# A change to a kernel

A Trainium2 kernel in Tile. Each change is traced through the code before it is run; then its result is given, and at the end why.

## The inputs

From the reference program:

~~~python
D_MODEL = 1024
BATCH = 1
SEQ = 256
DEPTH = 2
N_A_LAYERS = DEPTH // 2
N_B_LAYERS = DEPTH - N_A_LAYERS
EXPAND = 2
D_A = EXPAND * D_MODEL
POOL_WINDOWS = (2, 4, 8, 16)
N_POOL_GROUPS = len(POOL_WINDOWS)
POOL_GW = D_A // N_POOL_GROUPS
ATTN_PAIRS = ((128, 1), (512, 4), (2048, 16))
N_GROUPS = len(ATTN_PAIRS)
N_HEADS = 16
HEAD_DIM = D_MODEL // N_HEADS
D_B = N_HEADS * HEAD_DIM
BLK = 128
DN_ALPHA = (2 * DEPTH) ** 0.25
DN_BETA = (8 * DEPTH) ** -0.25
LN_EPS = 1e-5
NEG_INF = -1e30
GRID_W = 64
CTX_LEN = 256
HEAD_DIM_2 = 64
ROPE_THETA = 10000.0
ROPE_FREQS = HEAD_DIM_2 // 4
Q_BLOCK = 128
A_HEADS = 8
A_KV_HEADS = 2
B_HEADS = 4
B_V_DIM = 2 * HEAD_DIM_2
C_HEADS = 8
C_KV_HEADS = 2
C_WINDOW = 128
D_HEADS = 8
NA_ROWS = 8
NA_COLS = 16
EVEN_SPLITS = (A_HEADS * HEAD_DIM_2, A_KV_HEADS * HEAD_DIM_2, A_KV_HEADS * HEAD_DIM_2,
               2 * B_HEADS * HEAD_DIM_2, 2 * B_HEADS * HEAD_DIM_2, B_HEADS * B_V_DIM)
IN_WIDTH = sum(EVEN_SPLITS)
EPS = 1e-6
def setup_inputs(seed=0):
    out = dict(first_inputs(seed))
    for name, value in second_inputs(seed + 1).items():
        if name != "x":
            out[name + "_2"] = value
    return out
def setup_inputs(seed=0):
    import zlib
    import numpy as np
    out = dict(_drawn_inputs(seed))
    spreads = {}
    factors = {'scale_a': 3.795,
     'qk_norm_a_2': 8.0,
     'diff_subln_2': 6.116,
     'sink_c_2': 8.0,
     'rpb_d_2': 8.0}
    for name, (base, spread) in spreads.items():
        noise = np.random.default_rng([zlib.crc32(name.encode()), seed]).standard_normal(out[name].shape)
        drawn = base * np.exp(spread * noise) if base else spread * noise
        out[name] = __import__('jax').numpy.asarray(drawn.astype(out[name].dtype))
    for name, factor in factors.items():
        out[name] = (out[name] * factor).astype(out[name].dtype)
    return out
~~~

## The kernel

This version passes the check below. Parts that the changes do not touch are left out, as marked.

~~~python
import itertools
import numpy as np
import concourse.bass as bass
import concourse.tile as tile
from concourse import mybir
F32 = mybir.dt.float32
F32R = mybir.dt.float32r
AF = mybir.ActivationFunctionType
ALU = mybir.AluOpType
AX = mybir.AxisListType
PSUM = bass.MemoryType.PSUM
DRAM = bass.MemoryType.DRAM
ALPHA = 4.0 ** 0.25
DIL = ((128, 1), (512, 4), (2048, 16))
NEG = -1e30
LAM0 = 0.2
def host_constants():
    c = {}
    c["ident"] = np.eye(128, dtype=np.float32)
    t = np.arange(256)
    inv = np.stack([1.0 / np.minimum(t + 1, w) for w in (2, 4, 8, 16)]).astype(np.float32)
    c["inv_cnt"] = inv.reshape(1, 4, 256)
# ... lines 23 to 54 left out
def ahead(by):
    def deco(fn):
        def run(self, *a, **k):
            with self.tc.high_priority(by):
                return fn(self, *a, **k)
        return run
    return deco
class Kern:
    def __init__(self, tc, I, out, dbg=None):
        self.tc, self.nc, self.I, self.out = tc, tc.nc, I, out
        self.dbgo = dbg or {}
        self.clock = 0.0
        self.due = []
        self.sides = []
        self.budget = 0.0
        self.ratio = 0.0
        self.marks = set()
        self.mupto = 99
        self.nload = 0
        self.lo = "D"
    def dbg(self, name, ap):
        if name in self.dbgo:
            self.nc.gpsimd.dma_start(self.dbgo[name], ap)
    def defer(self, delay, fn):
        self.due.append((self.clock + delay, fn))
    def run_due(self, everything=False):
        while self.due and (everything or self.due[0][0] <= self.clock):
            _, fn = self.due.pop(0)
            fn()
    def tick(self, us):
        self.clock += us
        self.run_due()
        if self.sides:
            self.budget += us * self.ratio
            while self.budget > 0 and self.sides:
                self.step()
    def step(self):
        gen = self.sides.pop(0)
        try:
            self.budget -= next(gen)
            self.sides.append(gen)
        except StopIteration:
            pass
    def weave(self, gen, ratio, delay=0.0):
        if not self.sides:
            self.budget = 0.0
        self.sides.append(self.after_due(gen))
        self.ratio = ratio
        self.budget -= delay * ratio
    def after_due(self, gen):
        self.run_due(True)
        yield from gen
    def drain(self):
        while self.sides:
            self.step()
    def flush(self):
        self.run_due(True)
        self.drain()
    def stream(self, src):
        nc = self.nc
        k, c = src.shape[1], src.shape[2]
        n = k * c
        ws = self.wp.tile([128, 1024], F32, name="ws", tag="ws", bufs=4)
        nc.sync.dma_start(ws[:, :n].rearrange("p (k c) -> p k c", k=k), src)
        wh = self.wp.tile([128, 1024], F32R, name="wh", tag="wh", bufs=5)
        nc.scalar.copy(wh[:, :n], ws[:, :n])
        wl = self.wp.tile([128, 1024], F32R, name="wl", tag="wl", bufs=5)
        self.nload += 1
        if self.lo[self.nload % len(self.lo)] == "P":
            for i in range(0, n, 512):
                c = slice(i, i + 512)
                nc.gpsimd.tensor_tensor(wl[:, c], ws[:, c], wh[:, c].bitcast(F32), op=ALU.subtract)
        else:
            nc.vector.tensor_sub(wl[:, :n], ws[:, :n], wh[:, :n].bitcast(F32))
        return (wh[:, :n].rearrange("p (k c) -> p k c", k=k),
                wl[:, :n].rearrange("p (k c) -> p k c", k=k))
    def split(self, src, hi, lo):
        self.nc.scalar.copy(hi, src)
        self.nc.vector.tensor_sub(lo, src, hi.bitcast(F32))
    def fm(self, dt=F32R):
        return self.fmp.tile([128, 512], dt, name="fm", tag="fm")
    def fms(self, n, dt=F32R):
        return [self.fm(dt) for _ in range(n)]
    def ps(self, tag):
        return self.pp.tile([128, 512], F32, name="ps", tag="P", bufs=8)
    def t4(self):
        return self.tp.tile([128, 1024], F32, name="t4", tag="t4", bufs=2)
    def t2(self):
        return self.tp.tile([128, 512], F32, name="t2", tag="t2", bufs=5)
    def t1(self):
        return self.b2.tile([128, 256], F32, name="t1", tag="t1", bufs=4)
    def sm(self, n=8):
        return self.smp.tile([128, 8], F32, name="sm", tag="sm")[:, :n]
    def rstd(self, ss, scale, eps, extra=None):
        nc = self.nc
        n = ss.shape[-1]
        v = self.sm(n)
        if extra is None:
            nc.vector.tensor_scalar(v, ss, scale, eps, op0=ALU.mult, op1=ALU.add)
        else:
            nc.vector.tensor_scalar(v, ss, eps, extra, op0=ALU.add, op1=ALU.add)
        r = self.sm(n)
        with self.tc.high_priority(100):
            self.pow = nc.gpsimd.tensor_tensor(r, v, self.mhalf[:, :n], op=ALU.pow)
        return r
    def bcast_load(self, src):
        t = self.gbp.tile([128, 1024], F32, name="gb", tag="gb", bufs=2)
        self.nc.sync.dma_start(t, src.partition_broadcast(128))
        return t
    def mm3(self, ps, a, b, start, stop):
        nc = self.nc
        nc.tensor.matmul(ps, a[0], b[0], start=start, stop=False)
        nc.tensor.matmul(ps, a[0], b[1], start=False, stop=False)
        nc.tensor.matmul(ps, a[1], b[0], start=False, stop=stop)
# ... lines 169 to 197 left out
    def mods_loads(self, seq):
        nc = self.nc
        n = 0
        for l, run in seq:
            c0 = run[0] * 512
            for kt in range(8):
                rows = self.I["w_mod_2"][l, kt * 128:(kt + 1) * 128]
                tl = []
                for j in range(0, len(run), 2):
                    if n in self.mw:
                        t = self.b2.tile([128, 1024], F32, name="mw", tag="mw", bufs=2)
                        nc.sync.dma_start(t, rows[:, c0 + j * 512:c0 + j * 512 + 1024])
                        tl += [t[:, 0:512], t[:, 512:1024]]
                    else:
                        for m in (j, j + 1):
                            t = self.fm(F32)
                            nc.sync.dma_start(t, rows[:, c0 + m * 512:c0 + m * 512 + 512])
                            tl.append(t)
                n += 1
                self.mloaded = n
                yield tl
    def mfetch(self, n, upto=None):
        if upto is not None:
            self.mupto = upto
        for _ in range(n):
            if self.mloaded < self.mupto:
                self.mqueue.append(next(self.mload))
    def more(self, n):
        for _ in range(n):
            self.tick(next(self.M, 0.0))
    def mods(self, seq):
        nc, I = self.nc, self.I
        for l, run in seq:
            modc = self.modc[l]
            n = len(run)
            m = 32 * n
            c0 = run[0] * 512
            ps = self.ps("M")
            for kt in range(8):
                if not self.mqueue:
                    self.mqueue.append(next(self.mload))
                tl = self.mqueue.pop(0)
                for j in range(n):
                    nc.tensor.matmul(ps[32 * j:32 * j + 32, :], self.S[:, kt, :], tl[j],
                                     start=kt == 0, stop=kt == 7, tile_position=(0, 32 * j))
                self.mfetch(1)
                yield 0.94
            mr = self.fm(F32)
            nc.vector.tensor_copy(mr[:m], ps[:m])
            yield 0.0
            pt = self.ps("M")
            for k in range(4):
                nc.tensor.transpose(pt[:, k * 128:k * 128 + m], mr[:m, k * 128:(k + 1) * 128], self.ident[:m, :m])
            v = pt.rearrange("p (k j r) -> p r j k", k=4, j=4)[:, :, 0:n]
            bias = self.V2[:, l * 48 + run[0] * 4:l * 48 + (run[0] + n) * 4].rearrange("p (j k) -> p j k", j=n)
            for i in range(2):
                d = modc[:, i, run[0] * 4:(run[0] + n) * 4].rearrange("p (j k) -> p j k", j=n)
                nc.vector.tensor_add(d, v[:, i], bias)
            for which, cc, col, nrm in ((0, 2, 8, 0), (1, 8, 32, 2)):
                if cc in run:
                    for i in range(2):
                        nc.vector.scalar_tensor_tensor(self.ma[l][:, i, which], modc[:, i, col:col + 8], 1.0,
                                                       self.ncol(l, nrm), op0=ALU.add, op1=ALU.mult)
            for w, cc in ((0, 4), (1, 10)):
                if cc in run:
                    self.defer(6.0, lambda l=l, w=w, cc=cc: self.gate_rows(l, w, cc))
            yield 0.44
    def gate_rows(self, l, w, cc):
        nc = self.nc
        g = self.smp.tile([128, 16], F32, name="gc", tag="gc", bufs=1)
        c = 96 + l * 16 + w * 8
        nc.vector.tensor_mul(g.rearrange("p (i k) -> p i k", i=2), self.modc[l][:, :, cc * 4:cc * 4 + 8],
                             self.V2[:, c:c + 8].unsqueeze(1).to_broadcast([128, 2, 8]))
        ps = self.ps("M")
        nc.tensor.transpose(ps[:16, :128], g, self.ident)
        r = self.smp.tile([16, 128], F32, name="gr", tag="gr", bufs=1)
        nc.vector.tensor_copy(r, ps[:16, :128])
        nc.gpsimd.dma_start(self.gsc[l][w].rearrange("(r c) -> r c", c=128), r)
    def gate_tile(self, l, which, i):
        return self.bcast_load(self.gsc[l][which][i * 1024:i * 1024 + 1024])
    def ncol(self, l, n):
        o = {(0, 0): 32, (0, 2): 40, (1, 0): 48, (1, 2): 56}[(l, n)]
        return self.V[:, o:o + 8]
    def setup(self):
        nc, I = self.nc, self.I
        self.ident = self.cst.tile([128, 128], F32, name="ident")
        nc.sync.dma_start(self.ident, I["ident"])
        self.identr = self.cst.tile([128, 128], F32R, name="identr")
        nc.gpsimd.tensor_copy(self.identr, self.ident)
        self.xt = []
        for t in range(2):
            x = self.xtp.tile([128, 1024], F32, name="xt", tag="xt")
            nc.sync.dma_start(x, I["x"][0, t * 128:(t + 1) * 128])
            self.xt.append(x)
        rows = self.cst.tile([80, 128], F32, name="rows")
        r = 0
        for src in (I["scale_a"][0], I["ln_g"][0], I["ln_b"][0], I["norm_g_2"][0, 0], I["norm_g_2"][0, 2],
                    I["norm_g_2"][1, 0], I["norm_g_2"][1, 2], I["c_2"][0], I["c_ctx_2"]):
            n = src.shape[0] // 128
            nc.gpsimd.dma_start(rows[r:r + n], src.rearrange("(r c) -> r c", c=128))
            r += n
        rows2 = self.fm(F32)[:, 0:128]
        nc.gpsimd.dma_start(rows2[0:96], I["b_mod_2"].rearrange("l (r c) -> (l r) c", c=128))
        for l in range(2):
            for w in range(2):
                r = 96 + l * 16 + w * 8
                nc.gpsimd.dma_start(rows2[r:r + 8], I["norm_g_2"][l, 1 + 2 * w].rearrange("(r c) -> r c", c=128))
        self.mhalf = self.cst.tile([128, 8], F32, name="mhalf")
        nc.vector.memset(self.mhalf, -0.5)
        self.V = self.cst.tile([128, 80], F32, name="V")
        self.sch = self.cst.tile([128, 16], F32, name="sch")
        self.V2 = self.cst.tile([128, 128], F32, name="V2")
        self.S = self.cst.tile([128, 8, 32], F32, name="S")
        nc.vector.memset(self.S, 0.0)
        self.modc = [self.cst.tile([128, 2, 48], F32, name=f"modc{l}") for l in range(2)]
        self.ma = [self.cst.tile([128, 2, 2, 8], F32, name=f"ma{l}") for l in range(2)]
        self.gsc = [[self.dp.tile([2048], F32, name=f"gsc{l}{w}") for w in range(2)] for l in range(2)]
        def vectors():
            ps = self.ps("M")
            nc.tensor.transpose(ps[:, :80], rows, self.ident[:80, :80])
            nc.vector.tensor_copy(self.V, ps[:, :80])
            nc.vector.tensor_scalar_mul(self.sch, self.V[:, 0:16], 0.5)
            th = self.cst.tile([128, 16], F32, name="sth")
            cc = self.cst.tile([128, 16], F32, name="scc")
            nc.vector.tensor_scalar_mul(cc, self.V[:, 64:80], 0.5)
            nc.scalar.activation(th, self.V[:, 64:80], AF.Tanh, scale=0.5)
            for i in range(2):
                nc.vector.scalar_tensor_tensor(self.S[:, :, i], th[:, 8 * i:8 * i + 8], 1.0, cc[:, 8 * i:8 * i + 8],
                                               op0=ALU.add, op1=ALU.mult)
        def more_vectors():
            ps = self.ps("M")
            nc.tensor.transpose(ps[:, :128], rows2, self.ident)
            nc.vector.tensor_copy(self.V2, ps[:, :128])
        self.defer(3.0, vectors)
        self.defer(20.0, more_vectors)
    def tile_T(self, src, evac):
        pss = []
        for f4 in range(2):
            ps = self.ps("B")
            for f in range(4):
                c = (f4 * 4 + f) * 128
                self.nc.tensor.transpose(ps[:, f * 128:f * 128 + 128], src[:, c:c + 128], self.ident)
            pss.append(ps)
            if evac is not None:
                evac(f4, ps)
        return pss
    @staticmethod
    def by_residue(x, t=None):
        if t is None:
            return x.rearrange("p (c b a) -> p c b a", c=4, b=4)
        return x.rearrange("p (c b t a) -> p t a b c", c=4, b=4, t=2)[:, t]
# ... lines 349 to 368 left out
    def act256(hs, ls):
        def f(k):
            s = slice((k % 2) * 256, (k % 2) * 256 + 256)
            return hs[k // 2][:, s], ls[k // 2][:, s]
        return f
    @staticmethod
    def toks(act, t):
        return lambda k: tuple(x[:, t * 128:t * 128 + 128] for x in act(k))
    def layer_a(self):
        nc, I = self.nc, self.I
# ... lines 379 to 388 left out
        with self.tc.tile_pool(name="pa", bufs=1) as pa:
            inv = pa.tile([128, 4, 256], F32, name="inv")
            nc.gpsimd.dma_start(inv, I["inv_cnt"][0].partition_broadcast(128))
            NU = 4
            U = [pa.tile([128, 272], F32, name=f"u{i}") for i in range(NU)]
            W1 = [pa.tile([128, 272], F32, name=f"wa{i}") for i in range(2)]
            W2 = [pa.tile([128, 272], F32, name=f"wb{i}") for i in range(2)]
# ... lines 396 to 429 left out
            self.grp(pend, yh, yl)
        self.mfetch(4, 16)
        self.hh, self.hl = self.fms(4), self.fms(4)
        order = [g * 4 + i for g in (3, 2, 1, 0) for i in range(4)]
        ns, pw = self.out_norm(I["w_out_a"][0], order, self.act256(yh, yl), 0)
        def norm_T(t):
            self.tile_T(ns[t], self.hT_evac(self.act256(self.hh, self.hl), t, self.V[:, 16:24], self.V[:, 24:32], True))
            self.more((3, 1)[t])
        for t in range(2):
            norm_T(t)
# ... lines 440 to 443 left out
    def grp(self, p, yh, yl):
        nc, I = self.nc, self.I
        g, ph, pl, sgs = p
        act = self.act256(ph, pl)
        for fp in range(2):
            pss = self.up(I["w_grp_a"][0, g], fp * 256, act, 256, "BB", nk=4)
            for f in range(2):
                ft = g * 4 + fp * 2 + f
                s = slice(f * 256, f * 256 + 256)
                y = self.t1()
                nc.vector.scalar_tensor_tensor(y, pss[f], self.sch[:, ft:ft + 1], sgs[fp][:, s], op0=ALU.mult, op1=ALU.mult)
                self.split(y, yh[ft // 2][:, s], yl[ft // 2][:, s])
    def out_mm(self, w_src, order, act, lag, evac, before=None):
# ... lines 457 to 460 left out
        def mm(t, i, w, hfs=(0, 1)):
            a = self.toks(act, t)(order[i])
            for hf in hfs:
                self.mm3(pss[t][hf], a, tuple(x[:, 0, hf * 512:hf * 512 + 512] for x in w), i == 0, i == nk - 1)
            self.tick(0.65 * len(hfs))
# ... lines 466 to 481 left out
    def layer_norm(self, t, pss, gb=None):
        nc = self.nc
        r = self.t4()
        st = self.smp.tile([128, 2, 6], F32, name="st", tag="st")
# ... lines 486 to 505 left out
    def out_norm(self, w_src, order, act, l):
        nc, I = self.nc, self.I
        g = self.bcast_load(I["ln_g"][l])
        b = self.bcast_load(I["ln_b"][l])
        ns = []
        def ev(t, pss):
            ns.append(self.layer_norm(t, pss, (g, b) if l else None))
        self.out_mm(w_src, order, act, 4, ev)
        self.lng = (g, b)
        return ns, self.pow
    def layer_b(self):
# ... lines 517 to 544 left out
        with self.tc.tile_pool(name="pb", bufs=2) as pb:
            self.pb = pb
            self.dist = pb.tile([128, 2, 512], F32, name="dist", bufs=1)
            nc.gpsimd.dma_start(self.dist, I["dist"])
            for hp in range(8):
                kq = [[], []]
                for g in range(3):
# ... lines 552 to 563 left out
                    if hp < 5:
                        self.more(1)
                if hp == 5:
                    self.more(1)
                    self.mfetch(3, 24)
                self.drain()
                self.weave(self.attn1(hp, kq[1], kq[0], vt, mg[hp // 2][:, (hp % 2) * 256:(hp % 2) * 256 + 256]), 0.58)
            self.ratio = 0.6
            yh, yl = self.fms(4), self.fms(4)
# ... lines 573 to 586 left out
    def attn1(self, hp, q, k, vt, mg):
        nc = self.nc
        sbs = []
        for r in range(2):
            h = hp * 2 + r
            R = slice(64 * r, 64 * r + 64)
            sb = self.pb.tile([128, 2, 512], F32, name="sb")
            nm, ss, rs = self.sm(2), self.sm(2), self.sm(2)
            for qt in range(2):
                Q = slice(qt * 128, qt * 128 + 128)
# ... lines 597 to 635 left out
    def rms_tile(self, x):
        nc = self.nc
        n = self.t4()
        ss = self.sm(2)
        for hf in range(2):
            c = slice(hf * 512, hf * 512 + 512)
            nc.scalar.activation(n[:, c], x[hf], AF.Square, scale=1.0 / 32, accum_out=ss[:, hf:hf + 1])
        r = self.rstd(ss[:, 0:1], None, 1e-6, extra=ss[:, 1:2])
        for hf in range(2):
            c = slice(hf * 512, hf * 512 + 512)
            nc.vector.tensor_scalar_mul(n[:, c], x[hf], r)
        return n
    def norm_T(self, s, t, l, which, dst):
# ... lines 649 to 652 left out
        def f():
            g()
            g()
        def steps():
            ev = self.hT_evac(dst, t, a, b)
            pss = self.tile_T(n, None)
            yield
            for f4 in range(2):
                ev(f4, pss[f4])
            yield
        it = steps()
        g = lambda: next(it)
        f.half = g
        return f
    def rope(self, dst, src, nh, C, Sn):
        nc = self.nc
        a = self.t2()[:, :nh * 64]
        v = lambda x: x.rearrange("p (h d) -> p h d", h=nh)
        nc.vector.tensor_mul(v(a), v(src), C.unsqueeze(1).to_broadcast([128, nh, 64]))
        b = self.t2()[:, :nh * 64]
        w = lambda x: x.rearrange("p (h a f e) -> p h a f e", h=nh, a=2, f=2)
        s4 = Sn.rearrange("p (a f e) -> p a f e", a=2, f=2)
        for f in range(2):
# ... lines 676 to 693 left out
    def tables(self):
        nc, I, cst = self.nc, self.I, self.cst
        q = cst.tile([128, 128], F32, name="qkg")
# ... lines 697 to 700 left out
        for t in range(2):
            base = cst.tile([128, 128], F32, name=f"rope{t}")
# ... lines 703 to 705 left out
            for lst, g, nm in ((self.rq, self.gq, "q"), (self.rk, self.gk, "k")):
                tt = cst.tile([128, 128], F32, name=f"rope{nm}{t}")
                nc.gpsimd.tensor_tensor(tt[:, 0:64], C, g, op=ALU.mult)
                v = lambda x: x.rearrange("p (a f e) -> p a f e", a=2, f=2)
                for f in range(2):
                    nc.gpsimd.tensor_tensor(v(tt[:, 64:128])[:, :, f], v(Sn)[:, :, f], v(g)[:, :, 1 - f], op=ALU.mult)
                lst.append((tt[:, 0:64], tt[:, 64:128]))
        sub = cst.tile([128, 128], F32, name="subln")
# ... lines 714 to 725 left out
        self.lam = cst.tile([128, 1], F32, name="lam")
        nc.vector.tensor_scalar(self.lam, e[:, 0:1], e[:, 1:2], LAM0, op0=ALU.subtract, op1=ALU.add)
        self.cmask = cst.tile([128, 2, 128], F32, name="cmask")
        nc.sync.dma_start(self.cmask, I["cmask"])
        self.dm = cst.tile([128, 64], F32, name="dmask")
        nc.sync.dma_start(self.dm, I["dmask"])
        sk = cst.tile([128, 16], F32, name="sink")
# ... lines 733 to 735 left out
    def tmT(self, tms, nf, evac):
        nc = self.nc
        for f0 in range(0, nf, 2):
            m = min(2, nf - f0)
            ps = self.ps("B")
            for f in range(m):
                for t in range(2):
                    nc.tensor.transpose(ps[:, f * 256 + t * 128:f * 256 + t * 128 + 128],
                                        tms[t][:, (f0 + f) * 128:(f0 + f) * 128 + 128], self.ident)
            for f in range(m):
                evac(f0 + f, ps[:, f * 256:f * 256 + 256])
    def stack(self, n):
        q = self.t4().bitcast(F32R)
        v = q.rearrange("p (h s d) -> p h s d", h=8, s=2)
        self.split(n.rearrange("p (h d) -> p h d", h=8), v[:, :, 0], v[:, :, 1])
        return q
    def stackT(self, tms, dst):
        nc = self.nc
        for f in range(4):
            ps = self.ps("B")
            for r in range(2):
                for t in range(2):
                    nc.tensor.transpose(ps[:, r * 256 + t * 128:r * 256 + t * 128 + 128].bitcast(F32R),
                                        tms[t][:, (2 * f + r) * 128:(2 * f + r) * 128 + 128], self.identr)
            (nc.scalar.copy if f % 2 else nc.vector.tensor_copy)(dst[f], ps)
    def stack_q(self, p, scale):
        nc = self.nc
        q = self.fm()
        for r in range(2):
            R, O, c = slice(64 * r, 64 * r + 64), slice(64 - 64 * r, 128 - 64 * r), slice(r * 256, r * 256 + 256)
            nc.scalar.mul(q[R, c], p[R], scale)
            nc.vector.scalar_tensor_tensor(q[O, c], p[R], scale, q[R, c].bitcast(F32), op0=ALU.mult, op1=ALU.subtract)
        return q
    def stack_k(self, p):
        nc = self.nc
        kh, kl = self.fm(), self.fm()
        for r in range(2):
            R, O, c = slice(64 * r, 64 * r + 64), slice(64 - 64 * r, 128 - 64 * r), slice(r * 256, r * 256 + 256)
            nc.scalar.copy(kh[R, c], p[R])
            nc.vector.tensor_sub(kl[R, c], p[R], kh[R, c].bitcast(F32))
            for x in (kh, kl):
                nc.gpsimd.tensor_copy(x[O, c], x[R, c])
        return kh, kl
    def score2(self, ps, w, q, r, qt, k):
        c = slice(r * 256 + qt * 128, r * 256 + qt * 128 + 128)
        for i in range(2):
            self.nc.tensor.matmul(ps[:, :w], q[:, c], k[i][:, :w], start=i == 0, stop=i == 1)
    def split_T(self, dst, s):
        c = slice(s * 256, s * 256 + 256)
        return lambda f, ps: self.split(ps, dst[f][0][:, c], dst[f][1][:, c])
    def in_block(self, l, acts, c0, wd, sets, fin, before=None, ws=None):
        kk = 1024 // wd
# ... lines 788 to 791 left out
        before = dict(before or {})
# ... lines 793 to 809 left out
    def copy_T(self, dst, s):
        def f(ft, ps):
            (self.nc.scalar.copy if ft % 2 else self.nc.vector.tensor_copy)(dst[ft][:, s * 256:s * 256 + 256], ps)
        return f
    def soft(self, ps, n, sinkc=None, total=False):
# ... lines 815 to 819 left out
        e = self.b2.tile([128, 512], F32, name="e", tag="e", bufs=6)[:, :n]
# ... lines 821 to 832 left out
    def pT(self, e, nk, dst, qt):
        nc = self.nc
        ps = self.ps("B")
        for k in range(nk):
            nc.tensor.transpose(ps[:, k * 128:k * 128 + 128], e[:, k * 128:k * 128 + 128], self.ident)
        o = dst[:, :, qt * 128:qt * 128 + 128]
        nc.scalar.copy(o, ps[:, :nk * 128].rearrange("p (k q) -> p k q", k=nk))
    def attn_pairs(self, jobs, lag, mark=None, ready=lambda: True):
# ... lines 841 to 843 left out
        N = len(items)
        pv = []
        def do_pv(j):
            nk, score, v, vcol, dst, hook, sinks = jobs[j]
            o = self.ps("M")
            for k in range(nk):
                for r in range(2):
                    nc.tensor.matmul(o[64 * r:64 * r + 64, 0:256], v[k][:, vcol[r]:vcol[r] + 64], pts[j, r][:, k, :],
                                     start=k == 0, stop=k == nk - 1, tile_position=(0, 64 * r))
            self.split(o[:, :256], *dst())
        for n in range(N + lag + 1):
# ... lines 855 to 874 left out
            if 0 <= m < N:
                j, r, qt = items[m]
                nk = jobs[j][0]
                if qt == 0:
                    pts[j, r] = self.b2.tile([128, 4, 256], F32, name="pt", tag="pt", bufs=3)
# ... lines 880 to 883 left out
    def attn_diff(self, sets, qb, kb, v, osl, lag):
        nc = self.nc
        items = [(s, qt, j) for s in sets for qt in range(2) for j in range(4)]
        N = len(items)
# ... lines 888 to 890 left out
        def do_pv(m):
# ... lines 892 to 894 left out
                os_[s, qt] = self.ps("M")
# ... lines 896 to 900 left out
            if j == 3:
# ... lines 902 to 906 left out
                if qt == 1:
                    def fin(s=s):
                        self.tmT([obs[s, 0], obs[s, 1]], 4, lambda f, ps: self.split(ps, *osl(s)(4 + f)))
                        self.marks.add(("o", s))
                    fins.append((m + 5, fin))
        for n in range(N + lag + 2):
# ... lines 913 to 917 left out
            if n < N:
# ... lines 919 to 921 left out
                for m in range(2):
                    R = slice(64 * m, 64 * m + 64)
# ... lines 924 to 937 left out
            m = n - lag - 1
            if 0 <= m < N:
                do_pv(m)
                yield 0.22 * (2 + 2 * items[m][0])
            m = n - lag
            if 0 <= m < N:
                s, qt, j = items[m]
                nk = 2 + 2 * s
                pts[m] = self.t2().rearrange("p (k q) -> p k q", k=4)
                self.pT(st.pop(m), nk, pts[m][:, :nk], 0)
                yield nk * 0.11
    def residual(self, x, srcs, gb, out=None):
        nc = self.nc
        ss = self.sm(2)
        ts = [self.t2(), self.t2()]
        sq = self.t2()
        for hf in range(2):
            s = slice(hf * 512, hf * 512 + 512)
            nc.scalar.activation(sq, srcs[hf], AF.Square, scale=1.0 / 32, accum_out=ss[:, hf:hf + 1])
            nc.vector.tensor_mul(ts[hf], srcs[hf], gb[:, s])
        r = self.rstd(ss[:, 0:1], None, 1e-6, extra=ss[:, 1:2])
        for hf in range(2):
            nc.vector.scalar_tensor_tensor(x[hf], ts[hf], r, x[hf], op0=ALU.mult, op1=ALU.add)
            if out is not None:
                nc.sync.dma_start(out[:, hf * 512:hf * 512 + 512], x[hf])
    def joint_slots(self):
        return self.fms(8), self.fms(8)
    @staticmethod
    def half(joint, s):
        return lambda k: (joint[0][k][:, s * 256:s * 256 + 256], joint[1][k][:, s * 256:s * 256 + 256])
    def ctx_load(self, queue):
        tiles = [self.fms(2, F32) for _ in range(2)]
        for t in range(2):
            for hf in range(2):
                queue.dma_start(tiles[t][hf], self.I["ctx_2"][0, t * 128:(t + 1) * 128, hf * 512:hf * 512 + 512])
        return tiles
    def ctx_in(self):
        nc, I = self.nc, self.I
        self.X = {1: None, 0: self.ctx_load(nc.sync)}
        self.j0 = self.joint_slots()
        for t in range(2):
            self.defer(7.0 + 2 * t, self.norm_T(0, t, 0, 0, self.half(self.j0, 0)))
    def layer0(self):
        nc, I = self.nc, self.I
        self.X[1] = [(x[:, 0:512], x[:, 512:1024]) for x in self.xt]
        self.lo = "DP"
        acts = {s: self.half(self.j0, s) for s in (0, 1)}
        qa = [self.fms(4), self.fms(4)]
        ka = [self.fms(2) for _ in range(2)]
        va = self.fm(F32)
        qb = self.fms(4, F32)
        kb = self.fms(4, F32)
        vb = self.fms(4, F32)
        def raw(ps, scale=None):
            t = self.t2()[:, :ps.shape[-1]]
            if scale is None:
                nc.scalar.copy(t, ps)
            else:
                nc.scalar.mul(t, ps, scale)
            return t
        def fin_qa(s, pss):
            outs = []
            for t in range(2):
                n = self.t2()
                self.head_norm(n, pss[t], 8, 64)
                if s == 1:
                    self.rope(n, n, 8, *self.rq[t])
                else:
                    v = n.rearrange("p (h d) -> p h d", h=8)
                    nc.vector.tensor_mul(v, v, self.gq.unsqueeze(1).to_broadcast([128, 8, 64]))
                outs.append(self.stack(n))
            self.defer(10.0 if s else 8.0, lambda: self.stackT(outs, qa[s]))
        def fin_kv(s, pss):
            outs = []
            for t in range(2):
                nc.scalar.copy(va[:, (s * 2 + t) * 128:(s * 2 + t) * 128 + 128], pss[t][:, 128:256])
                n = self.t2()
                self.head_norm(n[:, 0:128], pss[t][:, 0:128], 2, 64)
                if s == 1:
                    self.rope(n[:, 0:128], n[:, 0:128], 2, *self.rk[t])
                else:
                    v = n[:, 0:128].rearrange("p (h d) -> p h d", h=2)
                    nc.vector.tensor_mul(v, v, self.gk.unsqueeze(1).to_broadcast([128, 2, 64]))
                self.dup(n)
                outs.append(n[:, 256:512])
            self.defer(8.0 if s else 5.0, lambda: self.tmT(outs, 2, self.split_T(ka, s)))
        def fin_b(dst, scale):
            def f(s, pss):
                outs = []
                for t in range(2):
                    n = raw(pss[t], scale)
                    if s == 1:
                        self.rope(n, n, 8, *self.rp[t])
                    outs.append(n)
                self.defer(6.0 if s else 2.0, lambda: self.tmT(outs, 4, self.copy_T(dst, s)))
            return f
        def fin_vb(s, pss):
            for t in range(2):
                (nc.scalar.copy if t else nc.vector.tensor_copy)(vb[s * 2 + t], pss[t])
        def x_in(t):
            f = self.norm_T(1, t, 0, 0, acts[1])
            def g():
                self.more((5, 3)[t])
                f()
            return g
        self.in_block(0, acts, 512, 256, (0, 1), fin_kv, {(1, t): x_in(t) for t in range(2)})
        for d in (4.0, 8.0):
            self.defer(d, lambda: self.more(1))
        self.lo = "DP"
        self.in_block(0, acts, 0, 512, (0, 1), fin_qa)
        self.lo = "D"
        o = {}
        def osl(s):
            c = slice(s * 256, s * 256 + 256)
            def f(k):
                if k not in o:
                    o[k] = (self.fm(), self.fm())
                return o[k][0][:, c], o[k][1][:, c]
            return f
        vav = [va[:, k * 128:k * 128 + 128] for k in range(4)]
        js = [(2 + 2 * s, lambda ps, r, qt, s=s, f=f: self.score2(ps, 256 + 256 * s, qa[s][f], r, qt, ka[f // 2]),
               vav, (f // 2 * 64, f // 2 * 64), lambda s=s, f=f: osl(s)(f), None, None)
              for f, s in ((0, 0), (1, 0), (0, 1), (1, 1), (2, 0), (3, 0), (2, 1), (3, 1))]
        self.weave(self.attn_pairs(js, 3, "a"), 0.85, 11.0)
        self.in_block(0, acts, 768, 512, (0, 1), fin_b(qb, 0.125))
        self.in_block(0, acts, 1280, 512, (0, 1), fin_b(kb, None))
        self.lo = "DP"
        wv = self.in_block(0, acts, 1792, 512, (0,), fin_vb)
        self.lo = "DDP"
        self.weave(self.attn_diff((0, 1), qb, kb, vb, osl, 2), 1.2)
        self.in_block(0, acts, 1792, 512, (1,), fin_vb, ws=wv)
        self.X[0] = self.ctx_load(nc.gpsimd)
        def fill(k):
            self.need_side(("o", 0) if k >= 4 else ("a", len(js) - 1))
        self.lo = "DDP"
        self.out_cols(0, osl, 0, fill)
        self.lo = "DP"
        self.j1 = self.joint_slots()
        for t in range(2):
            self.defer(11.0 + 2.0 * t, self.norm_T(0, t, 0, 1, self.half(self.j1, 0)))
        self.xT = []
        self.out_proj(0, osl, 1, lambda t: self.xT.append(self.norm_T(1, t, 0, 1, self.half(self.j1, 1))),
                      lambda k: self.need_side(("o", 1)) if k >= 4 else None)
        self.flush()
    def need_side(self, mark):
        while mark not in self.marks:
            self.step()
        return None
    def dup(self, n):
        v = n[:, 0:128].rearrange("p (h d) -> p h d", h=2)
        w = n[:, 256:512].rearrange("p (h r d) -> p h r d", h=2, r=2)
        for r in range(2):
            self.nc.gpsimd.tensor_copy(w[:, :, r], v)
    def out_cols(self, l, osl, s, fill):
        g = self.gate_tile(l, 0, 1 - s)
        pss = [[None, None], [None, None]]
        for k4, hf in ((0, 0), (0, 1), (4, 0), (4, 1)):
            src = self.I["w_out_2"][l, :, hf * 512:hf * 512 + 512].rearrange("(k p) c -> p k c", p=128)
            if k4 == 0:
                for t in range(2):
                    pss[t][hf] = self.ps("A")
            for k0 in (k4, k4 + 2):
                w = self.stream(src[:, k0:k0 + 2, :])
                fill(k0)
                for t in range(2):
                    for k in range(2):
                        a = self.toks(osl(s), t)(k0 + k)
                        self.mm3(pss[t][hf], a, tuple(x[:, k, :] for x in w), k0 + k == 0, k0 + k == 7)
                    self.tick(1.3)
            if k4 + hf == 4:
                for t in range(2):
                    c = self.fm(F32)
                    self.nc.scalar.copy(c, pss[t][0])
                    pss[t][0] = c
        for t in range(2):
            self.residual(self.X[s][t], pss[t], g)
    def out_proj(self, l, osl, s, then, before=None):
        g = []
        def ev(t, pss):
            if t == 0:
                g.append(self.gate_tile(l, 0, 1 - s))
            self.residual(self.X[s][t], pss, g[0])
            then(t)
        self.out_mm(self.I["w_out_2"][l], list(range(8)), osl(s), 4, ev, before)
    def mlp0(self):
        nc, I = self.nc, self.I
        joint = self.j1
        self.lo = "DP"
        ctx, x = slice(0, 256), slice(256, 512)
        xT = self.xT
        act = lambda k: (joint[0][k], joint[1][k])
        accs = [self.b2.tile([128, 1024], F32, name="acc", tag="acc", bufs=4) for _ in range(4)]
        def x_in():
            for f in xT:
                f()
        first = [(cols, fn, self.half(joint, s)) for s, cols, fn in ((0, ctx, None), (1, x, x_in))]
        for c in range(4):
            hh, hl = self.hidden(0, c, act, 512, first if c == 0 else None)
            if c == 0:
                self.lo = "D"
                self.mupto = 40
                self.weave(itertools.islice(self.M, 20), 0.06)
            for hf in range(2):
                pss = [self.ps("A") for _ in range(4)]
                src = I["w_mlp_out_2"][0, c * 1024:(c + 1) * 1024, hf * 512:hf * 512 + 512].rearrange("(k p) c -> p k c", p=128)
                last = c == 3 and hf == 1
                if last:
                    self.drain()
                    self.hs1 = {s: (self.fms(4), self.fms(4)) for s in (0, 1)}
                ws = []
                for k0 in range(0, 8, 2):
                    ws.append((k0, self.stream(src[:, k0:k0 + 2, :])))
                    if last and k0 < 6:
                        continue
                    for t in range(4):
                        for k0_, w in ws:
                            for k in range(2):
                                a = tuple(z[k0_ + k][:, t * 128:t * 128 + 128] for z in (hh, hl))
                                self.mm3(pss[t], a, tuple(z[:, k, :] for z in w), k0_ + k == 0, k0_ + k == 7)
                            self.tick(1.3)
                        if k0 == 6:
                            d = accs[t][:, hf * 512:hf * 512 + 512]
                            if c == 0:
                                nc.scalar.copy(d, pss[t])
                            else:
                                nc.vector.tensor_add(d, d, pss[t])
                            if last:
                                if t % 2 == 0:
                                    g = self.gate_tile(0, 1, 1 - t // 2)
                                a = accs[t]
                                self.residual(self.X[t // 2][t % 2], (a[:, 0:512], a[:, 512:1024]), g)
                                f = self.norm_T(t // 2, t % 2, 1, 0, self.act256(*self.hs1[t // 2]))
                                if t < 2:
                                    self.defer(9.0, f)
                                else:
                                    self.xT[t - 2] = f
                    ws = []
        self.flush()
    def hidden(self, l, c, act, ntok, first=None):
        nc = self.nc
        n = 8 if ntok == 512 else 4
        hh, hl = self.fms(n), self.fms(n)
        ft = 0
        while ft < 8:
            if first is not None and ft == 0:
                pss = self.up(self.I["w_mlp_in_2"][l], c * 1024, act, ntok, "BBBBB", parts=first)
            else:
                pss = self.up(self.I["w_mlp_in_2"][l], c * 1024 + ft * 128, act, ntok, "BB"[:8 - ft])
            for p in pss:
                if ntok == 512:
                    dh, dl = hh[ft], hl[ft]
                    r, q = self.t2(), self.t2()
                else:
                    s = slice((ft % 2) * 256, (ft % 2) * 256 + 256)
                    dh, dl = hh[ft // 2][:, s], hl[ft // 2][:, s]
                    r, q = self.t1(), self.t1()
                ft += 1
                nc.scalar.activation(r, p, AF.Relu)
                nc.vector.scalar_tensor_tensor(q, p, 0.0, r, op0=ALU.max, op1=ALU.mult)
                self.split(q, dh, dl)
        return hh, hl
    def mlp1(self):
        nc, I = self.nc, self.I
        act = self.act1
        self.lo = "D"
        for f in self.xT:
            f.half()
        pss = [[self.ps("A") for _ in range(2)] for _ in range(2)]
        both = [(t, hf) for t in range(2) for hf in range(2)]
        for c in range(4):
            hh, hl = self.hidden(1, c, act, 256)
            ha = self.act256(hh, hl)
            def mm(t, hf, k, w):
                kt = c * 8 + k
                self.mm3(pss[t][hf], self.toks(ha, t)(k), tuple(z[:, 0, hf * 512:hf * 512 + 512] for z in w),
                         kt == 0, kt == 31)
                self.tick(0.65)
            late = []
            for k in range(8):
                kt = c * 8 + k
                w = self.stream(I["w_mlp_out_2"][1, kt * 128:(kt + 1) * 128].rearrange("(k p) c -> p k c", p=128))
                if kt < 28:
                    for t, hf in both:
                        mm(t, hf, k, w)
                else:
                    late.append((k, w))
        g = self.gate_tile(1, 1, 0)
        for t, hf in both:
            for k, w in late:
                mm(t, hf, k, w)
            if hf == 1:
                self.residual(self.X[1][t], pss[t], g, self.out[0, t * 128:(t + 1) * 128])
    def bias_tiles(self):
        nc = self.nc
        T = self.T = [self.fm(F32)[:, 0:384] for _ in range(8)]
        for half in range(2):
            d0 = 5 - half
            for h in range(8):
                off = (h * 15 + d0) * 31 + 15
                src = self.toep[off:off + 64 * (self.toepW - 1)].rearrange("(q w) -> q w", w=self.toepW - 1)
                src = bass.AP(tensor=src.tensor, offset=src.offset, ap=[list(src.ap[0]), [31, 6], [1, 64]])
                nc.sync.dma_start(T[h][64 * half:64 * half + 64].rearrange("p (i c) -> p i c", i=6), src)
        for h in range(8):
            v = T[h].rearrange("p (i c) -> p i c", i=6)
            nc.gpsimd.tensor_tensor(v, v, self.dm.unsqueeze(1).to_broadcast([128, 6, 64]), op=ALU.add)
    def toeplitz(self):
        n = 8 * 15 * 31
        W = self.toepW = n + 64
        self.toep = self.dp.tile([64 * W + 4096], F32, name="toep")
        flat = self.I["rpb_d_2"][0].rearrange("h a b -> (h a b)")
        self.nc.gpsimd.dma_start(self.toep[0:64 * W].rearrange("(q w) -> q w", w=W)[:, 0:n], flat.partition_broadcast(64))
    def layer1(self):
        nc, I = self.nc, self.I
        acts = {s: self.act256(*self.hs1[s]) for s in (0, 1)}
        self.lo = "DP"
        vd = self.fms(4, F32)
        kc = [self.fms(2) for _ in range(2)]
        vc = self.fm(F32)
        qc = self.fms(4)
        def raw(ps, scale=None):
            t = self.t2()[:, :ps.shape[-1]]
            if scale is None:
                nc.scalar.copy(t, ps)
            else:
                nc.scalar.mul(t, ps, scale)
            return t
        def fin_qc(s, pss):
            outs = []
            for t in range(2):
                n = raw(pss[t], 0.125)
                self.rope(n, n, 8, *self.rp[t])
                outs.append(self.stack(n))
            self.defer(5.0, lambda: self.stackT(outs, qc))
        def fin_kv(s, pss):
            outs = []
            for t in range(2):
                nc.scalar.copy(vc[:, (s * 2 + t) * 128:(s * 2 + t) * 128 + 128], pss[t][:, 128:256])
                n = self.t2()
                nc.vector.tensor_copy(n[:, 0:128], pss[t][:, 0:128])
                if s == 1:
                    self.rope(n[:, 0:128], n[:, 0:128], 2, *self.rp[t])
                self.dup(n)
                outs.append(n[:, 256:512])
            self.defer(4.0, lambda: self.tmT(outs, 2, self.split_T(kc, s)))
        def fin_vd(s, pss):
            for t in range(2):
                (nc.scalar.copy if t else nc.vector.tensor_copy)(vd[s * 2 + t], pss[t])
        self.in_block(1, acts, 1792, 512, (0,), fin_vd)
        self.in_block(1, acts, 512, 256, (0, 1), fin_kv, {(1, t): self.xT[t] for t in range(2)})
        self.in_block(1, acts, 0, 512, (1,), fin_qc)
        qd = [(self.fm(), self.fm()) for _ in range(2)]
        oh, ol = self.fms(4), self.fms(4)
        oact = self.act256(oh, ol)
        vcv = [vc[:, k * 128:k * 128 + 128] for k in range(4)]
        jc, jd = [], []
        for f in range(4):
            kv = f // 2
            def hook(r, qt, ps):
                c = 384 if qt == 0 else 256
                nc.vector.tensor_add(ps[:, c:c + 128], ps[:, c:c + 128], self.cmask[:, qt])
            sinks = [(self.sink[:, 2 * f + r:2 * f + r + 1], self.sink[:, 8 + 2 * f + r:9 + 2 * f + r]) for r in range(2)]
            jc.append((4, lambda ps, r, qt, f=f: self.score2(ps, 512, qc[f], r, qt, kc[f // 2]), vcv, (kv * 64, kv * 64),
                       lambda f=f: oact(f), hook, sinks))
            def hook2(r, qt, ps, f=f):
                i0 = 2 - 2 * qt
                nc.vector.tensor_add(ps[:, 256:512], ps[:, 256:512], self.T[2 * f + r][:, i0 * 64:i0 * 64 + 256])
            def score(ps, r, qt, f=f):
                R = slice(64 * r, 64 * r + 64)
                c = (f % 2) * 256 + qt * 128
                self.mm3(ps, tuple(x[R, c:c + 128] for x in qd[f // 2]), tuple(x[R, :] for x in kd[f]), True, True)
            jd.append((4, score, vd, (f * 128, f * 128 + 64), lambda f=f: oact(4 + f), hook2, None))
        self.weave(self.attn_pairs(jc, 3, "c"), 0.75, 6.0)
        kd = [(self.fm(), self.fm()) for _ in range(4)]
        pss = self.up(I["w_in_2"][1], 1280, None, 512, "BBBB",
                      parts=((slice(0, 256), None, acts[0]), (slice(256, 512), None, acts[1])))
        for f in range(4):
            self.split(pss[f], *kd[f])
        self.bias_tiles()
        for f in range(2):
            pss = self.up(I["w_in_2"][1], 768 + f * 256, acts[1], 256, "BB")
            for r in range(2):
                hi, lo = (x[:, r * 256:r * 256 + 256] for x in qd[f])
                nc.scalar.mul(hi, pss[r], 0.125)
                nc.vector.scalar_tensor_tensor(lo, pss[r], 0.125, hi.bitcast(F32), op0=ALU.mult, op1=ALU.subtract)
        self.weave(self.attn_pairs(jd, 3, "d", lambda: "vd" in self.marks), 0.8, 1.0)
        self.in_block(1, acts, 1792, 512, (1,), fin_vd)
        self.marks.add("vd")
        self.mfetch(3, 48)
        self.ratio = 1.4
        hs = (self.fms(4), self.fms(4))
        self.act1 = self.act256(*hs)
        self.xT = []
        def before(k):
            self.need_side(("c", k) if k < 4 else ("d", k - 4))
        self.out_proj(1, lambda s: oact, 1, lambda t: self.xT.append(self.norm_T(1, t, 1, 1, self.act1)), before)
        self.flush()
        self.more(8)
        self.xT[0].half()
        self.more(1)
        self.xT[1].half()
        self.more(1)
    def run(self, stage=9):
        tc, nc, I = self.tc, self.nc, self.I
        from contextlib import ExitStack
        with ExitStack() as es:
            P = lambda name, bufs, **k: es.enter_context(tc.tile_pool(name=name, bufs=bufs, **k))
            es.enter_context(tc.manual_schedule(engines={mybir.EngineType.PE}))
            self.cst = P("cst", 1)
            self.wp = P("wp", 4)
            self.xtp = P("xt", 2)
            self.gbp = P("gb", 2)
            self.smp = P("sm", 16)
            self.tp = P("tp", 2)
            self.fmp = P("fm", 40)
            self.pp = P("pp", 1, space=PSUM)
            self.dp = P("dp", 1, space=DRAM)
            def phase(name, fn):
                with tc.tile_pool(name="ph" + name, bufs=2) as self.b2:
                    fn()
            def block1():
                self.setup()
                seq = [(l, [c, c + 1, c + 2, c + 3]) for l, cs in ((0, (0, 8, 4)), (1, (0, 4, 8))) for c in cs]
                self.mqueue, self.mload, self.M = [], self.mods_loads(seq), self.mods(seq)
                self.mw = [*range(3, 16), *range(24, 40)]
                self.mloaded = 0
                self.layer_a()
                if stage >= 2:
                    self.toeplitz()
                    self.layer_b()
                    self.ctx_in()
                    self.out_norm(I["w_out_b"][0], list(range(8)), self.y2, 1)
                    self.flush()
            phase("b1", block1)
            if stage < 3:
                return
            phase("m0", self.layer0)
            phase("f0", self.mlp0)
            if stage < 4:
                return
            phase("m1", self.layer1)
            phase("f1", self.mlp1)
def kernel(**inputs):
    import concourse.bacc as _bacc
    from concourse.bass_utils import run_bass_kernel_spmd as _run
    nc = _bacc.Bacc("TRN2", target_bir_lowering=False, num_devices=1)
    arrays, I = {}, {}
    host = {k: np.ascontiguousarray(v) for k, v in inputs.items()}
    host.update(host_constants())
    for name, a in host.items():
        arrays[f"in_{name}_dram"] = a
        I[name] = nc.dram_tensor(f"in_{name}_dram", a.shape, mybir.dt.from_np(a.dtype), kind="ExternalInput").ap()
    o = nc.dram_tensor("out_0_dram", (1, 256, 1024), F32, kind="ExternalOutput").ap()
    with tile.TileContext(nc) as tc:
        Kern(tc, I, o).run()
    r = _run(nc, [arrays], core_ids=[0])
    return r.results[0]["out_0_dram"]
~~~

## The check

Each version is built for the chip and then run in the instruction-level simulator with its race detector on. The run must end, and the outputs must be finite and agree with the reference within bounds. A version can fail by a data race, a semaphore race, a deadlock, NaN or inf, wrong values, a read of memory that it has not written, or a refusal by the build. The simulator fills memory that was never written with NaN and refuses most reads of bytes that still belong to an earlier tile. Tile gives a tile its slot at its first write; tiles of one tag take their slots in the order in which the code first writes them, while other ready work may be reordered; a deadlock over slots is found when the kernel is built.

## Change 1, to the kernel above

~~~diff
--- before.py
+++ after.py
@@ -1135,8 +1135,8 @@
             hh, hl = self.hidden(0, c, act, 512, first if c == 0 else None)
             if c == 0:
                 self.lo = "D"
-                self.mupto = 40
-                self.weave(itertools.islice(self.M, 20), 0.06)
+                self.mupto = 35
+                self.weave(itertools.islice(self.M, 15), 0.0450)
             for hf in range(2):
                 pss = [self.ps("A") for _ in range(4)]
                 src = I["w_mlp_out_2"][0, c * 1024:(c + 1) * 1024, hf * 512:hf * 512 + 512].rearrange("(k p) c -> p k c", p=128)
@@ -1144,6 +1144,7 @@
                 if last:
                     self.drain()
                     self.hs1 = {s: (self.fms(4), self.fms(4)) for s in (0, 1)}
+                    self.mfetch(1, 40)
                 ws = []
                 for k0 in range(0, 8, 2):
                     ws.append((k0, self.stream(src[:, k0:k0 + 2, :])))
@@ -1250,6 +1251,9 @@
         nc, I = self.nc, self.I
         acts = {s: self.act256(*self.hs1[s]) for s in (0, 1)}
         self.lo = "DP"
+        self.more(1)
+        for d in (4.0, 6.0):
+            self.defer(d, lambda: self.more(1))
         vd = self.fms(4, F32)
         kc = [self.fms(2) for _ in range(2)]
         vc = self.fm(F32)
@@ -1358,7 +1362,7 @@
                 self.setup()
                 seq = [(l, [c, c + 1, c + 2, c + 3]) for l, cs in ((0, (0, 8, 4)), (1, (0, 4, 8))) for c in cs]
                 self.mqueue, self.mload, self.M = [], self.mods_loads(seq), self.mods(seq)
-                self.mw = [*range(3, 16), *range(24, 40)]
+                self.mw = [*range(3, 16), *range(24, 35)]
                 self.mloaded = 0
                 self.layer_a()
                 if stage >= 2:
~~~

### Trace

1. The diff, hunk by hunk.
- `mlp0`: `mupto` 40→35, woven steps of `self.M` 20→15, ratio 0.06→0.0450.
- `mlp0`, last pass: `self.mfetch(1, 40)` after `hs1`; it touches tag `fm`.
- `layer1`: one `self.more(1)` and two deferred ones; they touch PSUM tag `P`, `mqueue` and `modc[1]`.
- `block1`: `mw` ends at 34, so loads 35 to 39 go from tag `mw` to four `fm` tiles each.

2. How many steps does one run of `mods` take? There are eight `yield 0.94`, one `yield 0.0` after the copy, and one `yield 0.44` after the transposes and adds: ten. `seq` has six runs: 60 steps and 48 loads. Runs 3, 4 and 5 are layer 1 chunks 0-3, 4-7 and 8-11, with loads 24-31, 32-39 and 40-47.

3. Where does `self.M` stand at `mlp0`? The printed calls are `self.more((3, 1)[t])` = 4, `layer_b` 5·3 + 1 = 16, `x_in` 5 + 3 = 8, and two deferred: 30. Parts of `layer_a`, `layer_b` and `in_block` are left out, so another call there cannot be excluded by print. The old total of 30 + 20 + 8 + 1 + 1 = 60 closes exactly. Limits 16, 24, 40 and 48 sit on the same run boundaries, and these support the count.

4. Old tail: 20 steps in `mlp0` finish runs 3 and 4, and the final 8 + 1 + 1 finish run 5.

5. New `mlp0`: steps 1-10 finish run 3. Steps 11-15 are kt 0..4 of run 4, needing loads 32..36. With limit 35, `mfetch` stops after load 34. At kt 3 the queue is empty, and `self.mqueue.append(next(self.mload))` fetches 35 regardless; kt 4 fetches 36. Starvation therefore does not occur.

6. Is `fm` overfilled (40 slots)? During the chunks: `j1` 16, hidden 16, `X[0]` 4, one load 4 = 40; each load's matmuls follow at once and free it. In the last pass `j1` is dead after `hidden`: hidden 16, `X[0]` 4, load 37 4, `hs1` 16 = 40. It fits, and `mfetch(1, 40)` brings only one load.

7. Does a PSUM accumulator held over the phase change matter? Tag `P` has 8 slots from `pp`, which outlives the phases. Run 4's tile holds one, leaving seven. Four `A` tiles in `out_proj` leave three for the woven work. The printed lines show no cycle; `attn_pairs` and `out_mm` are partly left out.

8. `layer1` steps: `self.more(1)` is kt 5 (load 37, fetch 38). The deferred calls are kt 6 and kt 7 (loads 38 and 39). `mloaded` is then 40 and fetching stops. That is 15 + 3 = 18 of the 20 steps. Missing are `nc.vector.tensor_copy(mr[:m], ps[:m])` and the step with transposes, `modc[1]` chunks 4-7 and `self.defer(6.0, ... self.gate_rows(l, w, cc))` for w = 0, cc = 4.

9. Does anything finish them before use? Between those defers and `self.more(8)`, `layer1` prints no call on `self.M`. `flush` drains sides and due items, but `self.M` is no longer in `sides`, since the islice ended.

10. Who reads the result? `out_proj(1, ...)` runs `g.append(self.gate_tile(l, 0, 1 - s))`, here `gate_tile(1, 0, 0)`, which DMAs `self.gsc[1][0][0:1024]`. Its only writer is `nc.gpsimd.dma_start(self.gsc[l][w]...)` inside `gate_rows(1, 0, 4)`, still unqueued. The read is traced before any write to that DRAM tile, so no dependency can order it after one. Formerly `gate_rows` was deferred in `mlp0` and run there.

11. Further on: the final `more(8)` performs the two missing steps plus kt 0..5 of run 5, and the two `more(1)` do kt 6 and 7. Run 5's copy and transposes never run. Then `ma[1][:, :, 1]` has no writer, although the second MLP norm should need it (the body of `norm_T` is partly left out), and `gate_tile(1, 1, 0)` in `mlp1` reads `gsc[1][1]`, also never written.

12. The slot and queue questions close. The step count does not: five steps leave `mlp0` and three come back. The first consequence is the load of `gsc[1][0]` before its first write, on every schedule. NaN spreading from it would be the second face of the same fault. The forecast is a read of unwritten memory, with the left-out lines as the remaining uncertainty over the count.

Verdict before the run: it reads memory that it has not written, or goes out of bounds (chance of passing: 6 in 100).

### Result

The version produced NaN or inf.

~~~text
NonfiniteError: gsc10_123 has 131072 nan elements, 100%
~~~

## Trying a fix

Steps 8 to 10 found this: 131072 is 128·1024, the shape of `gate_tile(1, 0, 0)`'s broadcast from `gsc10`, whose `gate_rows(1, 0, 4)` never gets queued. The change's `layer1` loop must supply two more steps of `self.M`, which also cures step 11's shortfall in run 5.

~~~diff
--- before.py
+++ after.py
@@ -1253,5 +1253,5 @@
         self.lo = "DP"
         self.more(1)
-        for d in (4.0, 6.0):
+        for d in (4.0, 6.0, 7.0, 9.0):
             self.defer(d, lambda: self.more(1))
         vd = self.fms(4, F32)
~~~

Five steps leave `mlp0` and five now run in `layer1`, so run 4 ends there and the last ten steps cover run 5. `gate_rows(1, 0, 4)` is queued long before `out_proj`. The added steps take one `fm` tile and two PSUM tiles, each soon released. `gate_rows` could hold later deferred work back in the list, and the left-out body of `in_block` leaves slot pressure uncertain, but both risks look small. Chance of passing: 87 in 100.

The patched version passed the check.

The run confirms that two more steps of `self.M` in `layer1` cure the fault; the patched version was not run on a chip. It does not show when the deferred work runs. The patch gives up no part of the change: five steps still move out of `mlp0`. The try says of `gate_rows(1, 0, 4)` "never gets queued"; the final `self.more(8)` does reach the step that defers it, but after the load.

## Why change 1 failed

The rule, that a value must be written before the read that is issued for it, comes from the code. Before the change these lines were protected by the 20 steps in `mlp0`: 30 + 20 = 50, with the deferred gate run there. A chip would be harmed too: it would multiply by whatever bytes that DRAM held.

The trace in hindsight. The trace found the cause, and its forecast of an unwritten read matches it, though the check reported it as NaN, which step 12 ranked as "the second face". Steps 8 to 10 decided it. Step 3 rested partly on left-out lines, and the message together with the passing run supports its count. Step 1 is wrong that the three added `layer1` steps touch `modc[1]`: by step 8 they are kt 5 to 7 of run 4, which write only the PSUM accumulator, and their fetches of loads 38 and 39 take `fm` tiles, which step 1 does not list for them. Step 11's second fault, run 5 ending at step 58 of 60, is absent from the patched version, whose count reaches 60. The pass also shows no build deadlock from steps 6 and 7 in that version, but settles nothing about the chip.

To carry over. When steps of a shared generator are moved between phases, add up the steps up to each consumer, including the copy and transpose steps after the matmuls, and check that the deferred DRAM write is itself issued before the load; that the step which defers it comes earlier is not enough.
